# A change to a kernel

A Trainium2 kernel in Tile. Each change is traced through the code before it is run; then its result is given, and at the end why.

## The reference

~~~python
import jax, jax.numpy as jnp
from jax import lax
import numpy as np
D_MODEL = 1024
BATCH = 1
SEQ = 2048
DEPTH = 1
A_HEADS = 8
A_HEAD_DIM = 64
A_WIDTH = A_HEADS * A_HEAD_DIM
DILATED_PATTERNS = ((128, 1), (512, 4), (2048, 16))
BLOCK = 128
B_HEADS = 8
B_NOPE_DIM = 64
B_ROPE_DIM = 32
B_V_DIM = 64
B_WIDTH = B_HEADS * B_V_DIM
Q_LORA_RANK = 256
KV_LORA_RANK = 128
ROPE_THETA = 10000.0
MIX_WIDTH = A_WIDTH + B_WIDTH
IN_SPLITS = (A_WIDTH, A_WIDTH, A_WIDTH, A_WIDTH, Q_LORA_RANK, KV_LORA_RANK, B_ROPE_DIM, B_WIDTH)
IN_WIDTH = A_WIDTH * 4 + Q_LORA_RANK + KV_LORA_RANK + B_ROPE_DIM + B_WIDTH
LN_EPS = 1e-5
RMS_EPS = 1e-6
DEEPNORM_ALPHA = (2 * DEPTH) ** 0.25
DEEPNORM_BETA = (8 * DEPTH) ** -0.25
kernel_name = "hybrid_dilated_mla_deepnorm"
def _split(h, sizes):
    out, start = [], 0
    for sz in sizes:
        out.append(h[..., start:start + sz])
        start += sz
    return out
def _rmsnorm(t, g):
    t32 = t.astype(jnp.float32)
    t32 = t32 * lax.rsqrt(jnp.mean(t32 * t32, axis=-1, keepdims=True) + RMS_EPS)
    return (t32 * g.astype(jnp.float32)).astype(t.dtype)
def _layernorm(t, g, b):
    t32 = t.astype(jnp.float32)
    mu = jnp.mean(t32, axis=-1, keepdims=True)
    var = jnp.mean(jnp.square(t32 - mu), axis=-1, keepdims=True)
    y = (t32 - mu) * lax.rsqrt(var + LN_EPS)
    return y * g.astype(jnp.float32) + b.astype(jnp.float32)
def _alibi_slopes(n_heads):
    return 2.0 ** (-8.0 * jnp.arange(1, n_heads + 1, dtype=jnp.float32) / n_heads)
def _rope_tables(seq_len, dim):
    inv_freq = ROPE_THETA ** (-jnp.arange(0, dim, 2, dtype=jnp.float32) / dim)
    ang = jnp.arange(seq_len, dtype=jnp.float32)[:, None] * inv_freq[None, :]
    ang = jnp.concatenate([ang, ang], axis=-1)
    return jnp.cos(ang), jnp.sin(ang)
def _apply_rope(t, cos, sin):
    half = t.shape[-1] // 2
    rot = jnp.concatenate([-t[..., half:], t[..., :half]], axis=-1)
    return t * cos + rot * sin
def _dilated_pattern(q, k, v, slopes, window, dilation):
    bsz, S, H, Dh = q.shape
    W = window // dilation
    n = S // dilation
    nb = -(-n // BLOCK)
    n_pad = nb * BLOCK
    n_prev = -(-W // BLOCK)
    span = (n_prev + 1) * BLOCK
    def residues(t):
        return t.reshape(bsz, n, dilation, H, Dh).transpose(0, 2, 1, 3, 4)
    qs = jnp.pad(residues(q), ((0, 0), (0, 0), (0, n_pad - n), (0, 0), (0, 0)))
    qs = qs.reshape(bsz, dilation, nb, BLOCK, H, Dh)
    def key_band(t):
        t = jnp.pad(residues(t), ((0, 0), (0, 0), (n_prev * BLOCK, n_pad - n), (0, 0), (0, 0)))
        t = t.reshape(bsz, dilation, nb + n_prev, BLOCK, H, Dh)
        return jnp.concatenate([t[:, :, i:i + nb] for i in range(n_prev + 1)], axis=3)
    kw, vw = key_band(k), key_band(v)
    qi = jnp.arange(BLOCK)[:, None]
    kj = jnp.arange(span)[None, :]
    rel = qi + n_prev * BLOCK - kj
    kpos = jnp.arange(nb)[:, None, None] * BLOCK - n_prev * BLOCK + kj[None]
    valid = (rel >= 0)[None] & (rel <= W)[None] & (kpos >= 0)
    bias = -slopes[:, None, None] * (rel * dilation).astype(jnp.float32)[None]
    s = jnp.einsum('brnqhd,brnkhd->brnhqk', qs, kw) * (Dh ** -0.5) + bias
    s = jnp.where(valid[:, None], s, -jnp.inf)
    m = jnp.max(s, axis=-1)
    p = jnp.exp(s - m[..., None])
    l = jnp.sum(p, axis=-1)
    acc = jnp.einsum('brnhqk,brnkhd->brnqhd', p, vw)
    def back(t):
        t = t.reshape((bsz, dilation, n_pad) + t.shape[4:])[:, :, :n]
        t = jnp.moveaxis(t, 1, 2)
        return t.reshape((bsz, S) + t.shape[3:])
    return back(acc), back(m.transpose(0, 1, 2, 4, 3)), back(l.transpose(0, 1, 2, 4, 3))
def _dilated_mixture(q, k, v):
    slopes = _alibi_slopes(q.shape[2])
    parts = [_dilated_pattern(q, k, v, slopes, w, d) for (w, d) in DILATED_PATTERNS]
    m_all = jnp.max(jnp.stack([pm for (_, pm, _) in parts], axis=0), axis=0)
    num = 0.0
    den = 0.0
    for acc, pm, pl in parts:
        wgt = jnp.exp(pm - m_all)
        num = num + acc * wgt[..., None]
        den = den + pl * wgt
    return num / den[..., None]
def _mla_attention(q_nope, q_rope, k_nope, k_rope, v):
    bsz, S, H, _ = q_nope.shape
    nb = S // BLOCK
    scale = (B_NOPE_DIM + B_ROPE_DIM) ** -0.5
    qn = jnp.moveaxis(q_nope.reshape(bsz, nb, BLOCK, H, -1), 1, 0)
    qr = jnp.moveaxis(q_rope.reshape(bsz, nb, BLOCK, H, -1), 1, 0)
    kpos = jnp.arange(S)
    def block(args):
        qn_b, qr_b, b = args
        s = (jnp.einsum('bqhd,bkhd->bhqk', qn_b, k_nope)
             + jnp.einsum('bqhd,bkd->bhqk', qr_b, k_rope)) * scale
        qpos = b * BLOCK + jnp.arange(BLOCK)
        s = jnp.where((kpos[None, :] <= qpos[:, None])[None, None], s, -jnp.inf)
        p = jax.nn.softmax(s, axis=-1)
        return jnp.einsum('bhqk,bkhd->bqhd', p, v)
    o = lax.map(block, (qn, qr, jnp.arange(nb)))
    return jnp.moveaxis(o, 0, 1).reshape(bsz, S, H, -1)
def setup_inputs(seed: int = 0) -> dict:
    key = jax.random.key(seed)
    ks = jax.random.split(key, 9)
    f32 = jnp.float32
    x = jax.random.normal(ks[0], (BATCH, SEQ, D_MODEL), f32)
    w_in = jax.random.normal(ks[1], (D_MODEL, IN_WIDTH), f32) * D_MODEL ** -0.5
    q_norm_g = 1.0 + 0.02 * jax.random.normal(ks[2], (Q_LORA_RANK,), f32)
    w_uq = jax.random.normal(ks[3], (Q_LORA_RANK, B_HEADS * (B_NOPE_DIM + B_ROPE_DIM)), f32) * Q_LORA_RANK ** -0.5
    kv_norm_g = 1.0 + 0.02 * jax.random.normal(ks[4], (KV_LORA_RANK,), f32)
    w_ukv = jax.random.normal(ks[5], (KV_LORA_RANK, B_HEADS * (B_NOPE_DIM + B_V_DIM)), f32) * KV_LORA_RANK ** -0.5
    w_o = jax.random.normal(ks[6], (MIX_WIDTH, D_MODEL), f32) * (MIX_WIDTH ** -0.5) * DEEPNORM_BETA
    ln_g = 1.0 + 0.02 * jax.random.normal(ks[7], (D_MODEL,), f32)
    ln_b = 0.02 * jax.random.normal(ks[8], (D_MODEL,), f32)
    return {"x": x, "w_in": w_in, "q_norm_g": q_norm_g, "w_uq": w_uq, "kv_norm_g": kv_norm_g,
            "w_ukv": w_ukv, "w_o": w_o, "ln_g": ln_g, "ln_b": ln_b}
def reference(x, w_in, q_norm_g, w_uq, kv_norm_g, w_ukv, w_o, ln_g, ln_b):
    bsz, S, _ = x.shape
    f32 = jnp.float32
    cos, sin = _rope_tables(S, B_ROPE_DIM)
    for _ in range(DEPTH):
        h = x @ w_in
        a_q, a_k, a_v, a_gate, c_q, c_kv, k_rope, b_gate = _split(h, IN_SPLITS)
        shp = (bsz, S, A_HEADS, A_HEAD_DIM)
        a_out = _dilated_mixture(a_q.reshape(shp).astype(f32), a_k.reshape(shp).astype(f32),
                                 a_v.reshape(shp).astype(f32))
        a_out = a_out.reshape(bsz, S, A_WIDTH).astype(x.dtype) * jax.nn.silu(a_gate)
        q = (_rmsnorm(c_q, q_norm_g) @ w_uq).reshape(bsz, S, B_HEADS, B_NOPE_DIM + B_ROPE_DIM)
        kv = (_rmsnorm(c_kv, kv_norm_g) @ w_ukv).reshape(bsz, S, B_HEADS, B_NOPE_DIM + B_V_DIM)
        q_nope = q[..., :B_NOPE_DIM].astype(f32)
        q_rope = _apply_rope(q[..., B_NOPE_DIM:].astype(f32), cos[:, None, :], sin[:, None, :])
        k_nope = kv[..., :B_NOPE_DIM].astype(f32)
        v = kv[..., B_NOPE_DIM:].astype(f32)
        k_r = _apply_rope(k_rope.astype(f32), cos, sin)
        b_out = _mla_attention(q_nope, q_rope, k_nope, k_r, v)
        b_out = b_out.reshape(bsz, S, B_WIDTH).astype(x.dtype) * jax.nn.silu(b_gate)
        y = jnp.concatenate([a_out, b_out], axis=-1) @ w_o
        x = _layernorm(DEEPNORM_ALPHA * x.astype(f32) + y.astype(f32), ln_g, ln_b).astype(x.dtype)
    return x
_drawn_inputs = setup_inputs
def setup_inputs(seed=0):
    import zlib
    import numpy as np
    out = dict(_drawn_inputs(seed))
    spreads = {}
    factors = {'q_norm_g': 8.0, 'w_uq': 2.702, 'kv_norm_g': 8.0, 'ln_g': 2.862, 'ln_b': 2.991}
    for name, (base, spread) in spreads.items():
        noise = np.random.default_rng([zlib.crc32(name.encode()), seed]).standard_normal(out[name].shape)
        drawn = base * np.exp(spread * noise) if base else spread * noise
        out[name] = __import__('jax').numpy.asarray(drawn.astype(out[name].dtype))
    for name, factor in factors.items():
        out[name] = (out[name] * factor).astype(out[name].dtype)
    return out
~~~

## The kernel

This version passes the check below. Parts that the changes do not touch are left out, as marked.

~~~python
from collections import deque
from contextlib import ExitStack
import numpy as np
import concourse.bass as bass
import concourse.tile as tile
from concourse import mybir
F32 = mybir.dt.float32
F32R = mybir.dt.float32r
BF16 = mybir.dt.bfloat16
AF = mybir.ActivationFunctionType
ALU = mybir.AluOpType
AX = mybir.AxisListType
# ... lines 13 to 15 left out
S = 2048
D = 1024
KT = D // P
NC = 4
CH = S // NC
NB = S // P
HEADS = 8
PAIRS = HEADS // 2
NEG = -1.0e30
# ... lines 25 to 32 left out
TA = 0.22
TB = 0.28
TC = 0.22
TD = 0.25
K1T = (4, 6, 8)
WOT = (16, 18.5, 21, 26.5, 25.5, 28)
# ... lines 39 to 44 stand in the diff
KT3 = (1, 2, 13, 14, 15, 16)
T2 = 0.4
G2 = 1
AD = lambda kb, h: kb % 3 == 1
PV = 0
EPD = 1
EPL = 0
WP = 0
WL = 2
OB = 2
LEAD4 = 98
ALPHA = 2.0 ** 0.25
SCALE_B = 96.0 ** -0.5
INV_FREQ = [
    "0x1.0000000000000p+0", "0x1.1feb340000000p-1", "0x1.43d1360000000p-2", "0x1.6c310e0000000p-3",
    "0x1.99999a0000000p-4", "0x1.ccab860000000p-5", "0x1.030dc40000000p-5", "0x1.235a720000000p-6",
    "0x1.47ae140000000p-7", "0x1.7089380000000p-8", "0x1.9e7c6e0000000p-9", "0x1.d22a500000000p-10",
    "0x1.0624de0000000p-10", "0x1.26d42c0000000p-11", "0x1.4b96be0000000p-12", "0x1.74eea60000000p-13",
# ... lines 63 to 68 stand in the diff
    out, in_ = (f32(t) if t.dtype == F32R else t for t in (out, in_))
    eng.dma_start(out=out, in_=in_)
def strip(ap):
    return ap.rearrange("p (r i) -> p i r", r=16)
def flat(ap):
    return ap
# ... lines 75 to 89 left out
class Order:
# ... lines 91 to 96 left out
    def _pin(self, ins):
        if self.prev is not None:
            self.tc.add_manual_dep(
                ins.ins, self.prev.name,
                mybir.DependencyInfo(mybir.DependencyClass.NoSync, mybir.DependencyReason.DATA), reason="order")
        self.prev = ins.ins
    def matmul(self, out, lhsT, rhs, start, stop):
        self._pin(self.tc.nc.tensor.matmul(out, lhsT, rhs, start=start, stop=stop))
# ... lines 105 to 119 left out
class InOrder:
    def __init__(self, tc, engine):
        self.tc, self.engine, self.prev = tc, engine, None
    def __getattr__(self, name):
        def call(*args, **kwargs):
            ins = getattr(self.engine, name)(*args, **kwargs)
            if self.prev is not None:
                self.tc.add_manual_dep(
                    ins.ins, self.prev.name,
                    mybir.DependencyInfo(mybir.DependencyClass.NoSync, mybir.DependencyReason.DATA), reason="order")
# ... lines 130 to 132 left out
def body(ctx, tc, a, out):
    nc = tc.nc
    pe, act = Order(tc), InOrder(tc, nc.scalar)
    dram = ctx.enter_context(tc.tile_pool(name="dram", bufs=1, space=DRAM))
    def scratch(name, shape):
        return dram.tile(shape, F32, name=name)
# ... lines 139 to 145 stand in the diff
    qrh, qrl = scratch("qrh", [256, S]), scratch("qrl", [256, S])
    knh, knl = scratch("knh", [512, S]), scratch("knl", [512, S])
    ssq, rms = scratch("ssq", [2, S]), scratch("rms", [2, S])
    krh, krl = scratch("krh", [32, S]), scratch("krl", [32, S])
    bv = scratch("bv", [S, 512])
    mixd = scratch("mixd", [D, S])
    mdr = scratch("mdr", [PAIRS, 3, 2, S])
    nmd = scratch("nmd", [PAIRS, 2, S])
    sums = scratch("sums", [2 * PAIRS * NC, 2, CH])
    const = ctx.enter_context(tc.tile_pool(name="const", bufs=1))
    ident = const.tile([P, P], F32, name="ident")
    dma(nc.scalar, out=ident, in_=a["ident"])
    identb = const.tile([P, P], BF16, name="identb")
    nc.vector.tensor_copy(identb, ident)
    ones = const.tile([P, 64], F32, name="ones")
    nc.vector.memset(ones, 1.0)
    msk = const.tile([P, 3, 512], BF16, name="msk")
    mxb = const.tile([P, 512], BF16, name="mxb")
    bigp = ctx.enter_context(tc.tile_pool(name="bigp", bufs=1))
    def big(shape, dt, name):
        return bigp.tile(shape, dt, tag="big", name=name, bufs=16)
    def three(o, lh, ll, rh, rl, n):
# ... lines 168 to 178 left out
    def load_pair(p, sync=nc.sync, room=None):
        d = {}
        cols = slice(p * P, (p + 1) * P)
        def rows(h):
            return slice((2 * p + h) * 64, (2 * p + h) * 64 + 64)
        def kx(h):
            t = d["KX", h] = big([P, S], F32R, "KX")
            dma(sync, out=t[0:64, :], in_=akh[rows(h), :])
            dma(sync, out=t[64:128, :], in_=akl[rows(h), :])
        def qx(h):
            t = d["QX", h] = big([P, S], F32R, "QX")
# ... lines 190 to 203 stand in the diff
                dma(sync, out=t[:, 4 * c : 4 * c + 4, :],
                    in_=av.rearrange("(c j v) d -> c j v d", c=4, v=4)[c, :, :, cols])
        def vc():
            t = d["vc"] = big([P, NB, P], F32, "vc")
            dma(sync, out=t, in_=av.rearrange("(j r) d -> j r d", r=16)[:, :, cols])
# ... lines 209 to 212 left out
    with ExitStack() as p1:
        wp = p1.enter_context(tc.tile_pool(name="wp", bufs=2))
        ps = p1.enter_context(tc.tile_pool(name="ps", bufs=1, space=PSUM))
        xraw = [big([P, 4, CH], F32, f"xr{g}") for g in range(2)]
        wraw = [big([P, 2, KT, P], F32, f"wr{g}") for g in range(2)]
        xt = []
        def room_x(c):
            xt.append([[big([P, 4, CH], F32R, f"x{w}{c}{g}") for g in range(2)] for w in "hl"])
# ... lines 221 to 228 left out
        def load_w(j, pool=None, tags=("wh", "wl"), parts=1):
# ... lines 230 to 233 left out
            for i in range(parts):
                ks = slice(i * n, (i + 1) * n)
                t = wp.tile([P, KT, P], F32, tag="ws", name="ws")
                dma(nc.sync, out=t[:, ks], in_=a["wi"][j][:, ks])
                nc.scalar.copy(h[:, ks], t[:, ks])
                nc.gpsimd.tensor_sub(l[:, ks], t[:, ks], f32(h[:, ks]))
            return h, l
        def m_tile(w, c):
            o = mm()
            run(three(o, lambda k: w[0][:, k, :], lambda k: w[1][:, k, :],
                      lambda k: xh(c, k), lambda k: xl(c, k), KT))
            return o
        def spill(st, o, hi_d, lo_d, rows, cols, scale=1.0):
            h = st.tile([P, CH], F32R, tag="hi", name="hi")
# ... lines 248 to 250 left out
            dma(nc.sync, out=hi_d[rows, cols], in_=h)
            dma(nc.sync, out=lo_d[rows, cols], in_=l)
        def spill_times(st, o, r, hi_d, lo_d, rows, cols):
            t = st.tile([P, CH], F32, tag="sc", name="sc", bufs=SCB)
            nc.vector.tensor_mul(t, o, r)
            spill(st, t, hi_d, lo_d, rows, cols)
        def spill_q(st, o, rows, cols):
            h = st.tile([P, CH], F32R, tag="hi", name="hi")
# ... lines 259 to 263 left out
            dma(nc.sync, out=aqn[rows, cols], in_=h)
            dma(nc.sync, out=aqh[rows, cols], in_=hs)
            dma(nc.sync, out=aql[rows, cols], in_=l)
# ... lines 267 to 269 left out
        with ExitStack() as p1a:
            sm = p1a.enter_context(tc.tile_pool(name="sm", bufs=1))
            st = p1a.enter_context(tc.tile_pool(name="sta", bufs=3))
            def load_x(c):
# ... lines 274 to 280 left out
                def split(k):
                    t = st[k - k % 2][:, k % 2, :]
                    act.copy(xh(c, k), t)
                    eng = nc.vector if c == 0 or k == 7 or (c == 1 and k % 2) else nc.gpsimd
                    eng.tensor_sub(xl(c, k), t, f32(xh(c, k)))
# ... lines 286 to 289 left out
            w3.append((wp.tile([P, KT, P], F32R, tag="wh", name="wh"), wp.tile([P, KT, P], F32R, tag="wl", name="wl")))
# ... lines 291 to 313 left out
            late = deque()
            for c in range(NC):
# ... lines 316 to 329 left out
                for j in range(3):
# ... lines 331 to 334 left out
                    for _ in range(min(len(late), 2) if c else 0):
                        late.popleft()()
                    if j != 1:
                        v = ps.tile([1, CH], F32, tag="nm", name="nm", bufs=2)
# ... lines 339 to 344 left out
                    late.append(square_sum)
            first = load_w(MT["ak"][0])
            while late:
                late.popleft()()
# ... lines 349 to 367 left out
        with ExitStack() as p1v:
# ... lines 369 to 371 left out
            for hf in range(2):
# ... lines 373 to 379 left out
                wvs.append(wv)
            keys(st, 0, first)
            inverse_roots()
            for hf in range(2):
# ... lines 384 to 386 left out
                for n in range(NB):
# ... lines 388 to 390 left out
                    run(three(o[:, 0:272], lambda k: xh(c, k)[:, blk], lambda k: xl(c, k)[:, blk],
# ... lines 392 to 410 left out
            dma(nc.sync, out=h, in_=cnh[j * P : (j + 1) * P, cols])
            l = pool.tile([P, CH], F32R, tag=f"cl{j}", name="cl", bufs=bufs)
            dma(nc.sync, out=l, in_=cnl[j * P : (j + 1) * P, cols])
            return h, l
        with ExitStack() as p1k:
            up = p1k.enter_context(tc.tile_pool(name="upk", bufs=1))
# ... lines 417 to 427 stand in the diff
            sink = up.tile([P, NB, 32], F32, name="sink")
            dma(nc.scalar, out=sink, in_=a["sink"])
            krs = st.tile([P, NB, 32], F32, tag="sc", name="krs", bufs=SCB)
            nc.gpsimd.tensor_mul(krs[:, :, 0:16], kr[:, :, 16:32], sink[:, :, 0:16])
            nc.gpsimd.tensor_mul(krs[:, :, 16:32], kr[:, :, 0:16], sink[:, :, 16:32])
            nc.gpsimd.tensor_mul(kr, kr, cosk)
# ... lines 434 to 436 left out
            def ukv(c):
                cols = slice(c * CH, (c + 1) * CH)
                ck = []
                def load():
                    ck.append(load_cn(up, 2, c, 2))
                    r = up.tile([P, CH], F32, tag="rk", name="rk", bufs=2)
                    dma(nc.sync, out=r, in_=rms[1, cols].partition_broadcast(P))
                    ck.append(r)
                def up_k(m):
                    ckh, ckl = ck[0]
                    o = mm()
                    drain(three(o, lambda k: wukv[0][:, m * P : (m + 1) * P], lambda k: wukv[1][:, m * P : (m + 1) * P],
                                lambda k: ckh, lambda k: ckl, 1))
                    spill_times(st, o, ck[1], knh, knl, slice(m * P, (m + 1) * P), cols)
                def up_v(b):
# ... lines 452 to 454 left out
                    drain(three(o, lambda k: ckh[:, blk], lambda k: ckl[:, blk],
# ... lines 456 to 463 left out
                def rot():
# ... lines 465 to 467 left out
                    h = st.tile([P, CH], F32R, tag="hi", name="kh")[0:32, :]
# ... lines 469 to 475 left out
            items = []
            work[0][0]()
            for c in range(NC):
                items += work[c][1][:2] + ([work[c + 1][0]] if c + 1 < NC else []) + work[c][1][2:]
            pe.plan(items, 8 * 24 - 6)
# ... lines 481 to 486 left out
        with ExitStack() as p1q:
# ... lines 488 to 490 left out
            def uq(c):
                cols = slice(c * CH, (c + 1) * CH)
                pre, rot = [], {}
                def load():
                    pre.extend([load_cn(up, 0, c, 2), load_cn(up, 1, c, 2)])
                    for n in ("cosq", "sinq"):
                        t = up.tile([P, CH], F32, tag=n, name=n)
                        dma(nc.sync, out=t, in_=a[n][:, cols])
                        pre.append(t)
                def up_q(m):
                    cn, (cos, sin), r = pre[0:2], pre[2:4], pre[4]
                    o = mm()
                    drain(three(o, lambda k: wuq[0][:, k * 768 + m * P : k * 768 + (m + 1) * P],
# ... lines 504 to 518 left out
                def load_r():
                    r = up.tile([P, CH], F32, tag="rq", name="rq")
                    dma(nc.sync, out=r, in_=rms[0, cols].partition_broadcast(P))
                    pre.append(r)
                up4, up5, *ups = (lambda m=m: up_q(m) for m in (4, 5, 0, 1, 2, 3))
                return load, [load_r, up4, ups[0], lambda: spill_rot(4), up5, ups[1], lambda: spill_rot(5), *ups[2:]]
            for i in range(4):
# ... lines 526 to 530 left out
                if i == 1:
                    work = [uq(c) for c in range(NC)]
                    items = []
# ... lines 534 to 540 left out
        with ExitStack() as p1g:
            gp = p1g.enter_context(tc.tile_pool(name="gp", bufs=1))
# ... lines 543 to 546 left out
            def guard(p):
# ... lines 548 to 559 left out
                def fill(kh, qh, m):
                    for h in range(2):
# ... lines 562 to 570 left out
                        for r in range(16):
                            todo.append((n3(q, r), n3(k, r), P, e - 4, m[:, 2, h * 16 + r :]))
                def block(g):
                    o = ps.tile([P, 512], F32, tag="nm", name="mx", bufs=2)
                    for i, (q, k, n, e, dst) in enumerate(todo[g : g + 2]):
                        pe.matmul(o[:, i * 256 : i * 256 + n], q, k, start=True, stop=True)
                    for i, (q, k, n, e, dst) in enumerate(todo[g : g + 2]):
                        oi = o[:, i * 256 : i * 256 + n]
                        nc.vector.tensor_tensor_reduce(
                            out=oi, in0=oi, in1=bias[:, e, 256 - n : 256], scale=1.0,
                            scalar=-3.0e38, op0=ALU.add, op1=ALU.max, accum_out=dst[:, 0:1])
                def last():
                    m = tiles[2]
                    o = mm()
                    for pat in range(3):
                        pe.transpose(o[0:32, pat * P : (pat + 1) * P], m[:, pat, :],
                                     ident if pat == 2 else perm[:, pat, :])
                    t = gp.tile([32, 3, P], F32, tag="mt", name="mt")
                    nc.scalar.mul(t, o[0:32, 0 : 3 * P].rearrange("p (a b) -> p a b", a=3), -1.0)
                    dst = mdr[p, 0].rearrange("h (c r b i) -> b (h c) r i", c=4, r=16, b=4)
                    for b in range(4):
                        dma(nc.sync, out=dst[b], in_=t[b * 8 : b * 8 + 8, 0, :].rearrange("p (r i) -> p r i", i=8))
                    dst = mdr[p, 1].rearrange("h (c u v i) -> v (h c) u i", c=4, u=4, v=4)
                    for v in range(4):
                        dma(nc.sync, out=dst[v], in_=t[v * 8 : v * 8 + 8, 1, :].rearrange("p (u i) -> p u i", u=4))
                    dst = mdr[p, 2].rearrange("h (c r i) -> h r c i", c=4, r=16)
                    for h in range(2):
                        dma(nc.sync, out=dst[h], in_=t[h * 16 : h * 16 + 16, 2, :].rearrange("p (c i) -> p c i", c=4))
                    u = gp.tile([32, 3, P], F32, tag="mu", name="mu")
                    dma(nc.sync, out=u, in_=mdr[p].rearrange("a h (s j) -> (h s) a j", j=P))
                    nm = gp.tile([32, P], F32R, tag="nmx", name="nmx")
                    nc.vector.tensor_tensor(out=u[:, 0, :], in0=u[:, 0, :], in1=u[:, 1, :], op=ALU.min)
                    nc.vector.tensor_tensor(out=nm, in0=u[:, 0, :], in1=u[:, 2, :], op=ALU.min)
                    dma(nc.sync, out=nmd[p].rearrange("h (s j) -> (h s) j", j=P), in_=nm)
                return load, [(lambda g=g: block(g)) for g in range(0, 96, 2)], last
            first, loads = load_pair(0)
# ... lines 607 to 610 left out
            for n, (i, c) in enumerate(seq):
# ... lines 612 to 617 left out
                if n == 12:
                    nc.vector.memset(mxb[:, 0:384], 0.0)
                    for dst, src, w_ in [(msk[:, k, :], a["mst"][:, k, :], 512) for k in range(3)] + [(mxb[:, 384:512], a["mxm"], 128)]:
                        t = gp.tile([P, CH], F32, tag="v", name="mst", bufs=3)
                        dma(nc.sync, out=t[:, 0:w_], in_=src)
                        nc.gpsimd.tensor_copy(dst, t[:, 0:w_])
                if n == GFIRST:
                    items = []
                    for p, (_, blocks, last) in enumerate(work):
                        items += blocks + ([work[p + 1][0]] if p + 1 < PAIRS else []) + [pause] * 3 + [last]
                        items += [pause] * GPAUSE
                    pe.plan(items, (30 - GFIRST) * 24 - 1)
                o = m_tile(w[i], c)
                if n == 30:
                    gl = big([P, 2, CH], F32, "gl")
# ... lines 633 to 641 left out
    with ExitStack() as p24:
        ep = p24.enter_context(tc.tile_pool(name="ep", bufs=1))
        ps = p24.enter_context(tc.tile_pool(name="ps2", bufs=1, space=PSUM))
# ... lines 645 to 651 left out
        def later(units, f):
            due.append([units, f])
# ... lines 654 to 659 left out
        held = []
        def chain(stream, g, three=False):
            stream = list(stream)
            for n in range(0, len(stream), g):
                two = stream[n : n + g]
                for s_, r_, w in two:
# ... lines 666 to 672 stand in the diff
                if not k:
                    pe.tick(left)
                held.extend(r_ for _, r_, _ in two)
        def finish():
            while held:
                held.pop(0)()
# ... lines 679 to 684 left out
        cut = lambda lo, hi: (lambda o: o[:, lo:hi])
        def pv(o, vt, items, es, first, last):
            for i, (of, blk, lo, hi) in enumerate(items):
                for h in range(2):
                    pe.matmul(of(o[64 * h : 64 * h + 64, :]), vt[:, blk, 64 * h : 64 * h + 64], es[h][:, lo:hi],
                              start=(first and i == 0), stop=(last and i == len(items) - 1))
        def divide(acc, cols, y, view, i, then):
# ... lines 692 to 700 left out
            def invert():
                dve.reciprocal(u, u)
                dma(sp, out=sums[i].rearrange("h (p j) -> (h p) j", j=8), in_=u)
                later(1.5, spread)
            def spread():
                dma(sp, out=r, in_=sums[i].unsqueeze(1).to_broadcast([2, 64, CH]))
                later(1.5, finish)
            def finish():
                dve.tensor_mul(view(y), view(y), r if view is flat else strip(r))
                later(1, then)
            later(1, invert)
        def attend(p, d):
            acc, osum = [], []
# ... lines 714 to 729 stand in the diff
                es, box = [], []
                def s_(i, w):
                    es.append([])
                    for h in range(2):
                        es[i].append(scores(h, specs[i][0], specs[i][1]))
                        pe.tick(w * T2)
                def r_(i):
                    if i == 0:
                        box.append(ps.tile([P, 512], F32, tag="o", name="o", bufs=OB))
# ... lines 739 to 741 left out
                for i in range(len(specs)):
                    stream.append((lambda w, i=i: s_(i, w), lambda i=i: r_(i), 1.0))
            for v in range(4):
# ... lines 745 to 750 left out
                        u * 128, (u + 1) * 128) for u in range(4)], "vc")
                def finish(o, es, v=v):
                    if v == 0:
                        acc.extend(ep.tile([P, S], F32, tag="acc", name="acc", bufs=2) for _ in range(2))
                        osum.extend(ep.tile([P, 512], F32, tag="osum", name="osum", bufs=5) for _ in range(4))
                    for h in range(2):
# ... lines 757 to 764 stand in the diff
                        nc.vector.tensor_copy(dst, ov[:, c])
                unit([t1, t2, t3], finish)
            for c in range(4):
                n = 4 * c
                t1 = (0, [(K1(n), Q1(n, 2), 256), (K1(n + 2), Q1(n + 2, 2), 256)],
# ... lines 770 to 772 left out
                if c:
                    t2[1].append((K1(n - 1), Q1(n, 1), 128))
                    t2[2].append((cut(0, 128), n - 1, 384, 512))
                def finish(o, es, c=c):
                    for h in range(2):
                        dst = acc[h][:, c * CH : (c + 1) * CH].rearrange("p (r b i) -> p b r i", r=16, b=4)
                        x1, x2 = (e[h].rearrange("p (b r i) -> p b r i", b=4, r=16) for e in es)
                        eng = nc.gpsimd if h < WP or (h < WL and p == PAIRS - 1) else nc.vector
                        eng.tensor_add(dst, dst, x1)
                        eng.tensor_add(dst[:, 1:4], dst[:, 1:4], x2[:, 0:3])
                        if c:
                            eng.tensor_add(dst[:, 0], dst[:, 0], x2[:, 3])
                    dst = osum[c].rearrange("p (r b i) -> p b r i", r=16, b=4)
                    nc.vector.tensor_add(dst, dst, o.rearrange("p (b r i) -> p b r i", b=4, r=16))
                    later(W1, lambda: epilogue(c))
# ... lines 788 to 796 left out
        def load_k2(p, h):
            t = big([P, S], F32R, "k2")
            ks[p, 2, h] = t
            dma(sp, out=t[0:64, :], in_=knh[(2 * p + h) * 64 : (2 * p + h) * 64 + 64, :])
            dma(sp, out=t[64:128, :], in_=krh.unsqueeze(0).to_broadcast([2, 32, S]))
        def load_k1(p, h):
            t = big([P, S], F32R, "k1")
            ks[p, 1, h] = t
            rows = slice((2 * p + h) * 64, (2 * p + h) * 64 + 64)
            dma(sp, out=t[0:64, :], in_=knh[rows, :])
            dma(sp, out=t[64:128, :], in_=knl[rows, :])
        def load_v(p):
            t = big([P, NB, P], F32, "vl")
            ks[p, "v"] = t
            dma(sp, out=t, in_=bv.rearrange("(n p) d -> p n d", p=P)[:, :, p * P : (p + 1) * P])
        def load_k3():
            t = big([P, S], F32R, "k3")
            ks[3] = t
            for h in range(2):
                dma(sp, out=t[64 * h : 64 * h + 32, :], in_=krl)
                dma(sp, out=t[64 * h + 32 : 64 * h + 33, :], in_=ali[0, 1:2, :])
# ... lines 818 to 823 left out
        def load_q(p, Q):
            cols = slice(Q * CH, (Q + 1) * CH)
            t = big([P, 4, CH], F32R, "ql")
            q3 = quarter()
            n, r = slice(p * P, (p + 1) * P), slice(p * 64, (p + 1) * 64)
            for rows, hs, src in ((slice(0, 64), slice(2, 4), qnh[n]), (slice(64, 96), slice(2, 4), qrh[r]),
                                  (slice(96, 128), slice(2, 4), qrl[r]), (slice(0, 64), slice(0, 2), qnl[n]),
                                  (slice(64, 128), slice(0, 2), qnh[n])):
                dma(sp, out=t[rows, hs, :], in_=src[:, cols].rearrange("(h d) s -> d h s", h=2))
# ... lines 833 to 836 left out
        ks, qs = {}, {}
        def guard3(i):
            p, Q = steps[i]
            box = {}
            def load():
                qs[i] = load_q(p, Q)
                box["m"] = ep.tile([P, 8, 4], F32, tag="m", name="m3", bufs=2)
            def one(h, j, kc):
                q2, k2, m = qs[i][1], [ks[p, 2, h] for h in range(2)], box["m"]
# ... lines 846 to 849 left out
                dst = m[:, h * 4 + j, kc : kc + 1]
                if kc < Q:
                    dve.tensor_reduce(out=dst, in_=o, op=ALU.max, axis=AX.X)
                else:
                    dve.tensor_tensor_reduce(
                        out=o[:, 0:n], in0=o[:, 0:n], in1=mxb[:, 512 - n : 512], scale=1.0, scalar=-3.0e38,
                        op0=ALU.add, op1=ALU.max, accum_out=dst)
# ... lines 857 to 870 left out
        def attend3(i):
# ... lines 872 to 904 left out
            def r_(kb):
                lo, n = span(kb)
                if kb == 0:
                    box.append(ps.tile([P, 512], F32, tag="o", name="o3", bufs=OB))
# ... lines 909 to 913 left out
                for h in range(2):
                    eng = dve if AD(kb, h) else nc.gpsimd
# ... lines 916 to 923 left out
            def epilogue():
                cols = slice(Q * CH, (Q + 1) * CH)
                rows = slice(512 + p * P, 512 + (p + 1) * P)
# ... lines 927 to 935 left out
        for i, (p, Q) in enumerate(steps):
            load, units, last = guard3(i)
            head = [load]
            if Q == NC - 1 and p:
                head = [lambda p=p: load_k2(p, 0), lambda p=p: load_k2(p, 1), load]
# ... lines 941 to 984 left out
        order = [6, 7, 4, 5, 2, 3, 0, 1]
        def load_wo(g):
            for hl in range(2):
                wo[hl].append(big([P, 2, D], F32R, "wo"))
# ... lines 989 to 994 left out
            for x in range(4):
                later(2.5 + x / 2, lambda x=x: split(x // 2, slice(x % 2 * 512, x % 2 * 512 + 512)))
        def load_mix(g):
            t = ep.tile([P, KT, 256], F32, tag="va", name="mf", bufs=2) if g == order[0] else big([P, KT, 256], F32, "mf")
            dma(sp, out=t, in_=mixd.rearrange("(k p) s -> p k s", p=P)[:, :, g * 256 : (g + 1) * 256])
            h = big([P, KT, 256], F32R, "mh")
            l = ep.tile([P, KT, 256], F32R, tag="acc", name="ml", bufs=2) if g == order[0] else big([P, KT, 256], F32R, "ml")
# ... lines 1002 to 1004 left out
            for k in range(0, KT, 2):
                later(MXT + k / 4, lambda k=k: split(k))
            return h, l
        def load_rows(n):
            t = (big([P, 2, D], F32, "xz") if n % 2 else ep.tile([P, 2, D], F32, tag="acc", name="xz", bufs=2))
# ... lines 1010 to 1012 left out
        for i, (p, Q) in enumerate(steps):
            units += weight[i]
            pe.plan(ahead(units), weight[i])
            if Q == NC - 2 and p + 1 < PAIRS:
                for t, f in zip(K1T, (lambda p=p: load_k1(p + 1, 0), lambda p=p: load_k1(p + 1, 1), lambda p=p: load_v(p + 1))):
                    later(t, f)
            if i == len(steps) - 4:
                mix = []
                for t, f in zip(WOT, [lambda g=g: load_wo(g) for g in range(4)] + [
                        lambda: mix.append(load_mix(order[0])), lambda: mix.append(load_rows(2 * order[0]))]):
                    later(t, f)
# ... lines 1024 to 1056 left out
        for i, g in enumerate(order):
            mh, ml = cur
            for b in range(2):
                n = 2 * g + b
                t = xz
                if b == 0 or i < 7:
                    xz = load_rows(n + 1 if b == 0 else 2 * order[i + 1])
                if b == 0 and i < 7:
                    cur = load_mix(order[i + 1])
                blk = slice(b * P, (b + 1) * P)
                end = i == 7 and b == 1
                stt = ep.tile([P, 4, 6], F32, tag="st", name="st4", bufs=2)
                parts = [(x, x + 256) for x in range(0, D, 256)] if end else [(0, CH), (CH, D)]
                for x, (lo, hi) in enumerate(parts):
                    fs = slice(lo, hi)
                    y = spsum()[:, 0 : hi - lo]
                    drain(three(y, lambda k: mh[:, k, blk], lambda k: ml[:, k, blk],
                                lambda k: wo[0][k // 2][:, k % 2, fs], lambda k: wo[1][k // 2][:, k % 2, fs], KT))
                    nc.vector.scalar_tensor_tensor(out=t[:, 1, fs], in0=t[:, 0, fs], scalar=ALPHA, in1=y,
                                                   op0=ALU.mult, op1=ALU.add)
# ... lines 1077 to 1082 stand in the diff
    ang = (np.arange(S, dtype=f)[:, None] * inv[None, :]).astype(np.float64)
    cos, sin = np.cos(ang).astype(f), np.sin(ang).astype(f)
    cos = np.concatenate([cos, cos], 1)
    sin = np.concatenate([-sin, sin], 1)
    order = np.arange(S).reshape(4, 32, 16).transpose(0, 2, 1).reshape(-1)
    c = {}
    c["cosq"], c["sinq"] = np.tile(cos.T, (4, 1)), np.tile(sin.T, (4, 1))
    for n, v in (("cosk", cos), ("sink", sin)):
        c[n] = v.reshape(NB, P, 32).transpose(1, 0, 2)
    j = np.arange(P)
    j1 = j.reshape(8, 16).T.reshape(-1)
    j2 = j.reshape(32, 4).T.reshape(-1)
    st = []
    for q in (j1, j2, j):
        cur = np.where(j[:, None] <= q[None, :], 0.0, NEG)
        prev = np.where(j[:, None] >= q[None, :], 0.0, NEG)
        st.append(np.concatenate([cur, cur if q is j else prev] * 2, 1))
    c["mst"] = np.stack(st, 1)
    c["mxm"] = np.where(j[:, None] >= j[None, :], 0.0, NEG)
    rel = j[:, None] + 128 - np.arange(256)[None, :]
    c["bias"] = np.stack([np.where((rel >= 0) & (rel <= 128), -8.0 * 2.0 ** -e * rel, NEG) for e in range(-3, 9)], 1)
    c["perm"] = np.stack([j[:, None] == q[None, :] for q in (j1, j2)], 1)
    rows, one = [], np.ones(S)
    for h in range(HEADS):
# ... lines 1107 to 1113 stand in the diff
    x, w_in = np.asarray(x)[0], np.asarray(w_in)
    w_uq, w_ukv, w_o = np.asarray(w_uq), np.asarray(w_ukv), np.asarray(w_o)
    d = {"x": x}
    d["xs"] = x.reshape(4, CH, KT, P).transpose(0, 3, 2, 1)
    cols = np.concatenate([w_in[:, 2048:2432], w_in[:, 512:1024], w_in[:, 0:512], w_in[:, 1536:2048], w_in[:, 2464:2976]], 1)
    d["wi"] = cols.reshape(KT, P, NMT, P).transpose(2, 1, 0, 3)
    wv = np.concatenate([w_in[:, 1024:1536], w_in[:, 2432:2464]], 1)
    d["wv"] = wv.reshape(KT, P, 2, 272).transpose(2, 1, 0, 3)
    q = w_uq.reshape(256, HEADS, 96)
    q = np.concatenate([q[:, :, :64].reshape(256, 512), q[:, :, 64:].reshape(256, 256)], 1)
    d["wuq"] = q.reshape(2, P, 768).transpose(1, 0, 2).reshape(P, 1536)
    kv = w_ukv.reshape(128, HEADS, 128)
    d["wukv"] = np.concatenate([kv[:, :, :64].reshape(128, 512), kv[:, :, 64:].reshape(128, 512)], 1)
    d["wo"] = w_o.reshape(KT, P, D).transpose(1, 0, 2)
    d["gain"] = np.concatenate([np.asarray(q_norm_g), np.asarray(kv_norm_g)]).reshape(3, P).T
    d["lng"], d["lnb"] = np.asarray(ln_g), np.asarray(ln_b)
    return {k: np.ascontiguousarray(v) for k, v in d.items()}
def kernel(**inputs):
# ... lines 1132 to 1135 left out
    aps = {k: nc.dram_tensor(k, v.shape, mybir.dt.from_np(v.dtype), kind="ExternalInput").ap() for k, v in arrays.items()}
    out = nc.dram_tensor("out_0_dram", (S, D), F32, kind="ExternalOutput").ap()
# ... lines 1138 to 1140 left out
    return r.results[0]["out_0_dram"].reshape(1, S, D)
~~~

## The check

Each version is built for the chip and then run in the instruction-level simulator with its race detector on. The run must end, and the outputs must be finite and agree with the reference within bounds. A version can fail by a data race, a semaphore race, a deadlock, NaN or inf, wrong values, a read of memory that it has not written, or a refusal by the build. The simulator fills memory that was never written with NaN and refuses most reads of bytes that still belong to an earlier tile. Tile gives a tile its slot at its first write; tiles of one tag take their slots in the order in which the code first writes them, while other ready work may be reordered; a deadlock over slots is found when the kernel is built.

## Change 1, to the kernel above

~~~diff
--- before.py
+++ after.py
@@ -39,6 +39,11 @@
 MARG = 2.5
 MXT = 3
 SPL = 8
+LEVELS = 4
+NL = 2**LEVELS - 1
+UADD = 2
+LAG = 1
+LATE = lambda p, which, h: p < 3 or which
 XSB = 2
 W1 = 1
 LT = (1, 2, 3, 4, 5, 6, 7, 14, 13, 20, 26)
@@ -63,6 +68,7 @@
 ]
 MT = {"cq": (0, 1), "ckv": (2,), "ak": (3, 4, 5, 6), "aq": (7, 8, 9, 10), "ag": (11, 12, 13, 14), "bg": (15, 16, 17, 18)}
 NMT = 19
+DBG = None
 def f32(ap):
     return ap.bitcast(F32)
 def dma(eng, out, in_):
@@ -139,7 +145,7 @@
     aqn, aqh, aql = (scratch(n, [512, S]) for n in ("aqn", "aqh", "aql"))
     akh, akl = scratch("akh", [512, S]), scratch("akl", [512, S])
     cnh, cnl = scratch("cnh", [384, S]), scratch("cnl", [384, S])
-    ali = scratch("ali", [HEADS, 5, S])
+    ali, later_ = scratch("ali", [HEADS, 5, S]), scratch("later", [2, NL, S])
     av = scratch("av", [S, 512])
     gat = scratch("gat", [D, S])
     qnh, qnl = scratch("qnh", [512, S]), scratch("qnl", [512, S])
@@ -190,14 +196,16 @@
             dma(sync, out=t[0:64, :], in_=aql[rows(h), :])
             dma(sync, out=t[64:128, :], in_=aqh[rows(h), :])
         def ky(h):
-            t = d["KY", h] = big([67, S], F32R, "KY")
+            t = d["KY", h] = big([67 + NL, S], F32R, "KY")
             dma(sync, out=t[0:64, :], in_=akh[rows(h), :])
             dma(sync, out=t[64:67, :], in_=ali[2 * p + h, 0:3, :])
+            dma(sync, out=t[67 : 67 + NL, :], in_=later_[0])
         def qy(h):
-            t = d["QY", h] = big([67, S], F32R, "QY")
+            t = d["QY", h] = big([67 + NL, S], F32R, "QY")
             dma(sync, out=t[0:64, :], in_=aqh[rows(h), :])
             dma(sync, out=t[64:66, :], in_=ali[2 * p + h, 3:5, :])
             dma(sync, out=t[66:67, :], in_=nmd[p, h : h + 1, :])
+            dma(sync, out=t[67 : 67 + NL, :], in_=later_[1])
         def vb():
             t = d["vb"] = room() if room else big([P, NB, P], F32, "vb")
             for c in range(4):
@@ -417,11 +425,12 @@
             st = p1k.enter_context(tc.tile_pool(name="stk", bufs=3))
             for h in range(4):
                 cols = slice(h * CH, (h + 1) * CH)
-                af = st.tile([5 * HEADS, CH], F32, tag="v", name="af", bufs=2)
+                af = st.tile([5 * HEADS + 2 * NL, CH], F32, tag="v", name="af", bufs=2)
                 dma(nc.sync, out=af, in_=a["ali"][:, cols])
-                ar = st.tile([5 * HEADS, CH], F32R, tag="hi", name="ar")
+                ar = st.tile([5 * HEADS + 2 * NL, CH], F32R, tag="hi", name="ar")
                 nc.scalar.copy(ar, af)
-                dma(nc.sync, out=ali.rearrange("h r s -> (h r) s")[:, cols], in_=ar)
+                dma(nc.sync, out=ali.rearrange("h r s -> (h r) s")[:, cols], in_=ar[0 : 5 * HEADS])
+                dma(nc.sync, out=later_.rearrange("h r s -> (h r) s")[:, cols], in_=ar[5 * HEADS :])
             wukv = load_up(up, "wukv", 1024)
             cosk = up.tile([P, NB, 32], F32, name="cosk")
             dma(nc.scalar, out=cosk, in_=a["cosk"])
@@ -666,7 +675,7 @@
                     s_(w)
                     go_on(w)
                 left = sum(w for _, _, w in two) * (1 - (TA + TB + TC if three else 2 * T2))
-                k = len(held)
+                k = max(0, len(held) - (0 if three else LAG))
                 for i in range(k):
                     held.pop(0)()
                     pe.tick(left * (1 - TD if i else TD) if k == 2 and three else left / k)
@@ -714,16 +723,31 @@
             def scores(h, which, blocks):
                 n = sum(w for _, _, w in blocks)
                 s = spsum()
-                pe.matmul(s[:, 0:n], identb, msk[:, which, 0:n], start=True, stop=False)
+                late = LATE(p, which, h)
+                if not late:
+                    pe.matmul(s[:, 0:n], identb, msk[:, which, 0:n], start=True, stop=False)
                 for kq in ("X", "Y"):
                     kt_, qt = d["K" + kq, h], d["Q" + kq, h]
                     off = 0
                     for i, (kf, qf, w) in enumerate(blocks):
-                        pe.matmul(s[:, off : off + w], kf(kt_), qf(qt), start=False,
+                        pe.matmul(s[:, off : off + w], kf(kt_), qf(qt), start=bool(late and kq == "X" and i == 0),
                                   stop=(kq == "Y" and i == len(blocks) - 1))
                         off += w
                 e = exps()
                 act.activation(e[:, 0:n], s[:, 0:n], AF.Exp, scale=0.125)
+                if late:
+                    pat = ((1, 16), (16, 8)), ((1, 4), (4, 32)), ((1, 128),)
+                    for first, sign in ((0, 1), (1, -1)) if which < 2 else ((0, 1),):
+                        m = n // 128
+                        v = e[:, 0:n].rearrange("p (b j) -> p b j", j=128)[:, first::2] if which < 2 else (
+                            e[:, 0:n].rearrange("p (b j) -> p b j", j=128))
+                        w = v.shape[1]
+                        if which < 2:
+                            v = v.rearrange("p b (r i) -> p b r i", r=pat[which][0][1])
+                            v = v if w > 1 else v[:, 0]
+                        nc.gpsimd.affine_select(out=v, in_=v, compare_op=ALU.is_ge, fill=0.0, base=0,
+                                                pattern=[[0, w]] * (w > 1) + [[sign * x, y] for x, y in pat[which]],
+                                                channel_multiplier=-sign)
                 return e
             stream = []
             def unit(specs, finish):
@@ -757,8 +781,9 @@
                         dst = acc[h].rearrange("p (c u v i) -> p v c u i", c=4, u=4, v=4)[:, v]
                         x1, x2 = (e[h].rearrange("p (c u i) -> p c u i", c=4, u=4) for e in es[0:2])
                         x3 = es[2][h].rearrange("p (u c i) -> p c u i", c=4, u=4)
-                        nc.gpsimd.tensor_add(dst, x1, x3)
-                        nc.gpsimd.tensor_add(dst[:, 1:4], dst[:, 1:4], x2[:, 0:3])
+                        eng = nc.vector if h < UADD else nc.gpsimd
+                        eng.tensor_add(dst, x1, x3)
+                        eng.tensor_add(dst[:, 1:4], dst[:, 1:4], x2[:, 0:3])
                     ov = o.rearrange("p (c u i) -> p c u i", c=4, u=4)
                     for c in range(4):
                         dst = osum[c].rearrange("p (u v i) -> p v u i", u=4, v=4)[:, v]
@@ -1077,6 +1102,10 @@
                     nc.vector.bn_stats(out=stt[:, x, :], in_=t[:, 1, fs])
                     go_on(4 / len(parts))
                 norm(n, t, stt[:, 0 : len(parts), :], 768 if end else CH)
+    if DBG is not None:
+        loc = locals()
+        for nm, ap in DBG.items():
+            nc.sync.dma_start(out=ap, in_=loc[nm])
 def constants():
     f = np.float32
     inv = np.array([float.fromhex(v) for v in INV_FREQ], dtype=f)
@@ -1107,7 +1136,13 @@
         k = 8.0 * 2.0 ** -(h + 1) * np.arange(S)
         q = 8.0 * 2.0 ** -(h + 1) * order
         rows += [k, one, one, one, -q]
-    c["ali"] = np.stack(rows, 0)
+    t, ks, qs = np.arange(S), [], []
+    for b in range(LEVELS):
+        bit, head = t >> (10 - b) & 1, t >> (11 - b)
+        for v in range(2**b):
+            ks.append(NEG * ((head == v) & (bit == 1)))
+            qs.append(((head == v) & (bit == 0))[order])
+    c["ali"] = np.stack(rows + ks + qs, 0)
     c["ident"] = np.eye(P, dtype=f)
     return {k: np.ascontiguousarray(v.astype(f)) for k, v in c.items()}
 def layout(x, w_in, q_norm_g, w_uq, kv_norm_g, w_ukv, w_o, ln_g, ln_b):
~~~

### Trace

1. Diff in order.
   - Constants LEVELS=4, NL=15, UADD=2, LAG=1 and LATE; DBG=None.
   - DRAM scratch `later` [2,15,S].
   - KY and QY grow from 67 to 82 partitions of tag "big", with one more DMA each.
   - `af`/`ar` grow from 40 to 70 partitions (tags "v", "hi"), and the store splits in two.
   - `chain` holds back LAG more PV steps.
   - `scores` drops the mask matmul when `late`, moves `start`, and adds GpSimd `affine_select` on `e`.
   - The accumulator adds of the v units move to Vector.
   - A DBG tail; `c["ali"]` gains 30 rows.

2. Constant rows. NL = 1+2+4+8 = 15. b=0: `bit` is t>>10&1, `head` is t>>11 = 0, one row. b=3: `bit` is t>>7&1, `head` is t>>8 in 0..7, eight rows. Total 40+15+15 = 70 rows, which equals `5 * HEADS + 2 * NL`. Key rows keep natural order; query rows take `[order]`, the same pairing as the existing `k` and `-q` rows. For key k and query q, a product is nonzero only at the first differing bit among bits 10..7, with k having 1 and q having 0. That means k lies in a later 128-block, and exactly one row contributes -1e30. A valid key k<=q never gets it.

3. Path of the rows. `ar[5 * HEADS :]` is 30 partitions, matching `later_.rearrange("h r s -> (h r) s")`: rows 0..14 are keys, 15..29 queries. KY reads `later_[0]` and QY `later_[1]`, each [15,S] into `t[67 : 67 + NL, :]`. All 82 partitions are written: 64, then 3 (QY 2+1), then 15. The stores come in p1k, before `load_pair(0)` in p1g. The write/read dependency through the DRAM tile is tracked as for `ali`. The name `later_` differs from the function `later`. A "big" slot costs S*4 = 8192 bytes per partition whatever the partition count, so space does not move. DMA has no start rule that partition 40 or 67 would break.

4. Contraction. K1/Q1 are not printed, yet the same functions serve X with 128 rows and Y with 67, so they must take the tile's whole partition range; Y now contracts over 82.

5. PSUM flags. Late, n=512, two blocks of 256: X block 0 start=True, X block 1 start=False, then Y0, Y1 False. Does X block 1 add onto stale data? The Trainium skill on PSUM says a first_mm clears the bits of the whole 2 KiB bank over the quadrants written, and a later matmul overwrites where the bit is clear. Output covers 128 partitions, `pe` pins program order, so X1 overwrites and Y adds. With which=2 and four 128 blocks the same holds. Not late (p=3, which=0): the mask matmul starts as before.

6. Does exp overflow without the mask? The unmasked wrong keys are later ones in the same natural 128-block and too-old ones. Too-old keys have a falling ALiBi term. Later ones gain at most 127 times the slope 0.5 = 63.5 after the 0.125 scale. Query and key entries are about unit normal, so the dot over 8 is of order 1; the excess over the guard maximum is some 10 at most, about 74, below 88. For dilation 16 the gain could have been 1000, but `ks` kills every key in a later 128-block. Finite.

7. `affine_select`, which=0. Columns are (r=16, i=8) with q = 16i+r, as `j1` gives. The pattern [[1,16],[16,8]] gives q; channel_multiplier -1 gives q-k >= 0 on even blocks (cur). Sign -1 gives k-q >= 0 on odd blocks (prev). Both match `cur` and `prev` in `constants`. Even/odd alternation matches `[cur, prev] * 2`; K1(n) against two query blocks gives cur then prev, and the appended `384, 512` block is the fourth, prev.

8. Short case c=0, t2: x2[:, 0:3] is used, so n=384. first=0 picks blocks 0 and 2, w=2, pattern three dims, v [P,2,16,8]. first=1 picks block 1, w=1, `v[:, 0]` is [P,16,8] and the pattern has two dims. Consistent. which=1: (4,32), q = 4i+r, equal to `j2`. which=2: `u*128` over u in range(4) gives n=512, w=4, pattern [[0,4],[1,128]], sign +1 only. Consistent with `cur, cur`.

9. Legality: GpSimd works in place on `e`, which is SBUF since PV reads it as a matmul operand. No PSUM is touched. Tile orders exp, selects, PV and adds through the access history of `e`. The cross-core hazard needs a different core's partitions; each core keeps its own here.

10. `chain` with LAG. Trips: held 0, k=0; held 1, k=0; held 2, k=1; steady two held. `left / k` only runs when k>0, and `if not k` ticks. Entering `three`, k=2 flushes both. Nothing is lost: `finish` still drains.

11. Can the longer hold deadlock? A v unit has three specs, six `e` tiles live until its `finish`. Two items of the next unit may now score first: ten tiles instead of eight. The bufs of `exps` and `spsum` are left out. If `e` slots ran short, the exp of the second item would wait, but its score matmuls need only PSUM; the PE then reaches the old r_(2), whose `e` is already computed, and the Vector adds free the slots. A cycle would need the PSUM score slots to run out too, which the printed lines do not show. At a pair boundary both held items are the c=3 ones, so they keep no additional "big" tile beyond what the last one kept already.

12. Vector adds: `eng` is Vector for h<2; operands are SBUF starting at partition 0; later adds to `acc` on either engine are ordered by Tile. DBG is None, so the tail is skipped.

13. Weighing. Masks, level rows, flags and shapes close. The riskiest new access is the in-place `affine_select` over unmasked exponentials; `ks.append(NEG * ((head == v) & (bit == 1)))` keeps them finite, and the pattern equals j1/j2. The remaining doubt is slot depth under LAG and the builder's acceptance of the stepped select. A pass is forecast.

Verdict before the run: it passes the check (chance of passing: 80 in 100).

### Result

The version passed the check.

## Why change 1 passed

A near version produced NaN or inf:

~~~text
NonfiniteError: dt.float32@s_5752_set:[[512, 128], [1, 512]]_acted has 6946 nonfinite elements, 10.5987548828125%
~~~

From that version to this one:

~~~diff
--- before.py
+++ after.py
@@ -40,4 +40,6 @@
 MXT = 3
 SPL = 8
+LEVELS = 4
+NL = 2**LEVELS - 1
 UADD = 2
 LAG = 1
@@ -144,5 +146,5 @@
     akh, akl = scratch("akh", [512, S]), scratch("akl", [512, S])
     cnh, cnl = scratch("cnh", [384, S]), scratch("cnl", [384, S])
-    ali = scratch("ali", [HEADS, 5, S])
+    ali, later_ = scratch("ali", [HEADS, 5, S]), scratch("later", [2, NL, S])
     av = scratch("av", [S, 512])
     gat = scratch("gat", [D, S])
@@ -195,12 +197,14 @@
             dma(sync, out=t[64:128, :], in_=aqh[rows(h), :])
         def ky(h):
-            t = d["KY", h] = big([67, S], F32R, "KY")
+            t = d["KY", h] = big([67 + NL, S], F32R, "KY")
             dma(sync, out=t[0:64, :], in_=akh[rows(h), :])
             dma(sync, out=t[64:67, :], in_=ali[2 * p + h, 0:3, :])
+            dma(sync, out=t[67 : 67 + NL, :], in_=later_[0])
         def qy(h):
-            t = d["QY", h] = big([67, S], F32R, "QY")
+            t = d["QY", h] = big([67 + NL, S], F32R, "QY")
             dma(sync, out=t[0:64, :], in_=aqh[rows(h), :])
             dma(sync, out=t[64:66, :], in_=ali[2 * p + h, 3:5, :])
             dma(sync, out=t[66:67, :], in_=nmd[p, h : h + 1, :])
+            dma(sync, out=t[67 : 67 + NL, :], in_=later_[1])
         def vb():
             t = d["vb"] = room() if room else big([P, NB, P], F32, "vb")
@@ -422,9 +426,10 @@
             for h in range(4):
                 cols = slice(h * CH, (h + 1) * CH)
-                af = st.tile([5 * HEADS, CH], F32, tag="v", name="af", bufs=2)
+                af = st.tile([5 * HEADS + 2 * NL, CH], F32, tag="v", name="af", bufs=2)
                 dma(nc.sync, out=af, in_=a["ali"][:, cols])
-                ar = st.tile([5 * HEADS, CH], F32R, tag="hi", name="ar")
+                ar = st.tile([5 * HEADS + 2 * NL, CH], F32R, tag="hi", name="ar")
                 nc.scalar.copy(ar, af)
-                dma(nc.sync, out=ali.rearrange("h r s -> (h r) s")[:, cols], in_=ar)
+                dma(nc.sync, out=ali.rearrange("h r s -> (h r) s")[:, cols], in_=ar[0 : 5 * HEADS])
+                dma(nc.sync, out=later_.rearrange("h r s -> (h r) s")[:, cols], in_=ar[5 * HEADS :])
             wukv = load_up(up, "wukv", 1024)
             cosk = up.tile([P, NB, 32], F32, name="cosk")
@@ -1132,5 +1137,11 @@
         q = 8.0 * 2.0 ** -(h + 1) * order
         rows += [k, one, one, one, -q]
-    c["ali"] = np.stack(rows, 0)
+    t, ks, qs = np.arange(S), [], []
+    for b in range(LEVELS):
+        bit, head = t >> (10 - b) & 1, t >> (11 - b)
+        for v in range(2**b):
+            ks.append(NEG * ((head == v) & (bit == 1)))
+            qs.append(((head == v) & (bit == 0))[order])
+    c["ali"] = np.stack(rows + ks + qs, 0)
     c["ident"] = np.eye(P, dtype=f)
     return {k: np.ascontiguousarray(v.astype(f)) for k, v in c.items()}
~~~

`scores` now skips the mask matmul for every `late` call, so `act.activation(..., AF.Exp, scale=0.125)` sees keys later than the query before `affine_select` zeroes them. ALiBi works against the mask there. With the row `8.0 * 2.0 ** -(h + 1)` and the 0.125 scale, head 0 gains 0.5 per position, and float32 exp overflows a little above 88. Inside one 128-position block the gain is at most 127 × 0.5 = 63.5. At stride 4 it reaches 508 × 0.5 = 254, and at stride 16 it reaches 2032 × 0.5 = 1016.

The rows appended by `ks.append(NEG * ((head == v) & (bit == 1)))` and the matching `qs` prevent this. For any key in a later 128-block, bits 10 to 7 give exactly one product of -1e30, and exp returns 0. Only gains up to 63.5 remain, and `affine_select` removes those.

The near version lacks exactly these rows, and its message names an `_acted` [128, 512] tile: 6946 of 65536 elements is 10.5988 %. The likely source is `which` 1 on head 0. There the gain is 2 per key step, so steps of 45 or more exceed 88, about 83 × 84 / 2 = 3486 per current block and 6972 for two. The message does not name the call. The deciding rule comes from the code's arithmetic.

On a chip. No chip run of this version is shown, and a pass in the simulator leaves that open.

The trace in hindsight. The forecast was right, and by the right cause. Step 6 decided it: without the level rows the exponent grows far past overflow, and with them the ALiBi gain is at most 63.5, about 74 with the step's allowance for the scores. Step 2 supplied the one-product argument. 

Step 6 named only stride 16 as the overflow case; stride 4, up to 254, overflows too and fits the message's count better. Its allowance of "some 10" for the score excess is an estimate. Steps 4 and 11 rested on left-out lines (`K1`/`Q1`, and the depths behind `exps` and `spsum`). Step 8's n=384 was inferred from `x2[:, 0:3]`. The pass settles the two doubts of step 13: slot depth under `LAG`, and the builder's acceptance of the stepped in-place select.

To carry over. When a causal mask is moved from before an exp to after it, compute the largest unmasked exponent for each stride and head, ALiBi gain included, and find the term that keeps it below about 88 at the activation itself.
